# A change to a kernel

A Trainium2 kernel in raw Bass. Each change is traced through the code before it is run; then its result is given, and at the end why.

## The inputs

From the reference program:

~~~python
D_MODEL = 1024
BATCH = 1
SEQ = 512
DEPTH = 2
HEAD_DIM = 64
N_Q_HEADS = 8
N_KV_HEADS = 2
ATTN_WIDTH = N_Q_HEADS * HEAD_DIM
KV_WIDTH = N_KV_HEADS * HEAD_DIM
LRU_HEADS = 4
LRU_WIDTH = LRU_HEADS * HEAD_DIM
CONV_GROUPS = 4
CONV_WIDTH = CONV_GROUPS * HEAD_DIM
MIX_WIDTH = ATTN_WIDTH + LRU_WIDTH + CONV_WIDTH
IN_SPLITS = (ATTN_WIDTH, KV_WIDTH, KV_WIDTH, LRU_WIDTH, LRU_WIDTH, CONV_WIDTH, CONV_WIDTH, CONV_WIDTH)
IN_PROJ_WIDTH = sum(IN_SPLITS)
WINDOW = 128
BLOCK = 128
LRU_CONV_K = 4
SHORT_CONV_K = 3
LRU_C = 8.0
D_FF = ((8 * D_MODEL // 3 + 127) // 128) * 128
N_SUBLAYERS = 3
N_MOD = 3 * N_SUBLAYERS
EPS = 1e-6
NEG_INF = -1e30
GRID_W = 64
CTX_LEN = 256
N_MIXERS = 4
QBLOCK = 128
ROPE_BASE = 10000.0
LN_EPS = 1e-5
RMS_EPS = 1e-6
NEG_INF_2 = -1e30
DEEPNORM_ALPHA = (2.0 * DEPTH) ** 0.25
DEEPNORM_BETA = (8.0 * DEPTH) ** -0.25
MLA_HEADS = 16
MLA_NOPE_DIM = 64
MLA_ROPE_DIM = 32
MLA_V_DIM = 64
MLA_Q_LORA = 384
MLA_KV_LORA = 256
NA_HEADS = 16
NA_ROWS = 8
def setup_inputs(seed=0):
    out = dict(first_inputs(seed))
    for name, value in second_inputs(seed + 1).items():
        if name != "x":
            out[name + "_2"] = value
    return out
def setup_inputs(seed=0):
    import zlib
    import numpy as np
    out = dict(_drawn_inputs(seed))
    spreads = {}
    factors = {'attn_sinks': 2.971,
     'lru_gate_a_b': 8.0,
     'lru_gate_x_b': 8.0,
     'g_final': 2.831,
     'ctx_2': 5.454,
     'ada_b_2': 8.0,
     'ffn_conv_b_2': 37.583,
     'mla_q_norm_2': 8.0,
     'mla_kv_norm_2': 8.0,
     'mla_w_qb_2': 4.497,
     'na_rpb_2': 64.0}
    for name, (base, spread) in spreads.items():
        noise = np.random.default_rng([zlib.crc32(name.encode()), seed]).standard_normal(out[name].shape)
        drawn = base * np.exp(spread * noise) if base else spread * noise
        out[name] = jnp.asarray(drawn.astype(out[name].dtype))
    for name, factor in factors.items():
        out[name] = (out[name] * factor).astype(out[name].dtype)
    return out
~~~

## The kernel

This version passes the check below. Parts that the changes do not touch are left out, as marked.

~~~python
import numpy as np
import concourse.bass as bass
from concourse import mybir
F32 = mybir.dt.float32
F32R = mybir.dt.float32r
ACT = mybir.ActivationFunctionType
ALU = mybir.AluOpType
AX_X = mybir.AxisListType.X
ds = bass.ds
P = 128
D = 1024
S = 512
C = 256
KD = D // P
DEPTH = 2
FF = 2816
FC = FF // P
# ... lines 18 to 25 left out
NQ, HD = 8, 64
# ... lines 27 to 36 left out
PER = 4
# ... lines 38 to 40 left out
ROWS = S // GRID
# ... lines 42 to 45 left out
        self.at = {}
# ... lines 47 to 53 left out
        self.eng, self.sem, self.n = eng, sem, 0
# ... lines 55 to 62 left out
    def loop(self, count, per, body, unroll=0):
# ... lines 64 to 78 left out
    return [
        ("c", rows(a["c"], "a (k q) -> (a k) q")),
        ("c_2", rows(a["c_2"], "a (k q) -> (a k) q")),
        ("c_ctx", rows(a["c_ctx_2"], "(k q) -> k q")),
        ("b_mod", rows(a["b_mod"], "l (k q) -> (l k) q")),
        ("ada_b", rows(a["ada_b_2"], "l (k q) -> (l k) q")),
        ("g_norm", rows(a["g_norm"], "l s (k q) -> (l s k) q")),
        ("g_final", rows(a["g_final"], "(k q) -> k q")),
        ("ln1_g", rows(a["ln1_g_2"], "l (k q) -> (l k) q")),
        ("ln1_b", rows(a["ln1_b_2"], "l (k q) -> (l k) q")),
        ("ln2_g", rows(a["ln2_g_2"], "l (k q) -> (l k) q")),
        ("ln2_b", rows(a["ln2_b_2"], "l (k q) -> (l k) q")),
        ("fconv_w", rows(a["ffn_conv_w_2"], "l t (k q) -> (l t k) q")),
        ("fconv_b", rows(a["ffn_conv_b_2"], "l (k q) -> (l k) q")),
        ("lconv_w", rows(a["lru_conv_w"], "l t (k q) -> (l t k) q")),
        ("lconv_b", rows(a["lru_conv_b"], "l (k q) -> (l k) q")),
        ("gate_a_b", rows(a["lru_gate_a_b"], "l (k q) -> (l k) q")),
        ("gate_x_b", rows(a["lru_gate_x_b"], "l (k q) -> (l k) q")),
        ("lam", rows(a["lru_lambda"], "l (k q) -> (l k) q")),
        ("sconv_w", rows(a["sc_conv_w"], "l t (k q) -> (l t k) q")),
        ("q_norm", rows(a["mla_q_norm_2"], "l (k q) -> (l k) q")),
        ("kv_norm", rows(a["mla_kv_norm_2"], "l (k q) -> (l k) q")),
    ]
def weight_panels(w):
    return w.rearrange("(k p) n -> p k n", p=P)
def gu_step(w, half, norm_first, gemv=None, lanes=1, conv=None, N=S, ctx=False):
    k0, n = HALVES[half]
# ... lines 106 to 112 stand in the diff
SUMS = {None: {}, "ln": {}, "square": dict(squared=KD, square_summed=1), "mean": dict(mean_summed=1)}
HT = S // 2
def tail_of(step):
    return [KD - 1] if step["kind"] == "dn" else [KD - 2, KD - 1]
def squares_before_tail(n):
    return dict(squared=KD - n, pre_summed=1)
def ctx_in_of(i, j):
    return ((0,), (1, 2), (3,), (4, 5), (6,), (7,), (), ())[2 * i + j]
def dn_step(w, half, gate, gemv=None, lanes=1, N=S, ctx=False, sums=None, turns_rows=False, ctx_in=None):
    k0, nk = HALVES[half]
    wp = weight_panels(w)
    return dict(kind="dn", iters=KD // 2, shapes=[(nk, P)] * 2, nk=nk, gate=gate, gemv=gemv, lanes=lanes, N=N, ctx=ctx, sums=sums, turns_rows=turns_rows, ctx_in=ctx_in,
                dma=lambda i, j: [(None, wp[:, k0:k0 + nk, ds(j * P + i * (2 * P), P)])],
                totals=dict(down0=KD // 2, down1=KD // 2, **(squares_before_tail(1) if sums == "square" else SUMS[sums]),
                            **(dict(hc_tr=KD // 2, hc_in=KD // 2) if turns_rows else {}), **(dict(h_full=KD, h_hi=KD, h_ready=KD) if ctx_in else {})))
def proj_step(dma, gate, ctx_gate=None, sums=None, order=tuple(range(KD))):
    return dict(kind="proj", iters=2, shapes=[(KD, 2 * P)] * 2, gate=gate, ctx_gate=ctx_gate, sums=sums, order=order, N=S, ctx=False,
                dma=dma, totals=dict(proj0=2, proj1=2, **(squares_before_tail(2) if sums == "square" else SUMS[sums])))
def mods_of(l):
    m, cm = (lambda k: 2 * G_ADA + l * 2 * ADA_PANELS + k * KD), (lambda k: CTX_COL + l * 2 * ADA_PANELS + k * KD)
    return mods_step(G_ADA + (l + 1) * ADA_PANELS, [(m(0), m(6), m(0)), (cm(0), cm(6), m(0))], None,
                     plus=[(m(1), None), (m(4), None), (cm(1), None), (cm(4), None)])
def plan_block2(a, col, last_dn):
    steps = []
    for l in range(DEPTH):
        m = lambda k: 2 * G_ADA + l * 2 * ADA_PANELS + k * KD
        cm = lambda k: CTX_COL + l * 2 * ADA_PANELS + k * KD
        wo = weight_panels((a["mla_w_o_2"] if l == 0 else a["na_w_o_2"])[0])
        w_gu, w_dn = a["ffn_w_in_2"][l], a["ffn_w_out_2"][l]
        conv = (col["fconv_w"] + l * 3 * 2 * FC, col["fconv_b"] + l * 2 * FC)
        ln = lambda n, p: col[f"ln{n}_{p}"] + l * KD
        if l == 0:
            steps += [rms_step((m(1), m(0)), last_dn, None, g=col["g_final"]),
                      mla_in_step(a), mla_step(a),
                      dict(kind="gather", ctx=True, totals=dict(h_hi=KD + 1, h_ready=1 + KD // 2, oc_low=KD // 2)),
                      dict(kind="alpha", ctx=True, totals={})]
        else:
            steps += [dict(na_step(a), before=steps[-1])]
        steps += [dict(proj_step(lambda i, j, wo=wo: [(None, wo[:, :, ds(j * 2 * P + i * (4 * P), 2 * P)])], m(2),
# ... lines 152 to 154 left out
        ln_c = [] if l else [dict(norm_step("ln_x", ln(1, "g"), ln(1, "b"), N=C, ctx=True, then=(cm(4), cm(3)), dst="c1"), inside=True)]
        steps += [gu_step(w_gu, 0, True, conv=conv), *ln_c, dict(dn_step(w_dn, 0, m(5)), inner=ln_c[0] if ln_c else None, update=ln_x1),
                  gu_step(w_gu, 1, False, conv=conv), dn_step(w_dn, 1, m(5), sums="ln" if l else "mean")]
        if l == 1:
            steps += [end_step(steps[-1], a["ln2_g_2"][l:l + 1, :], a["ln2_b_2"][l:l + 1, :])]
        else:
            m1, cm1 = (lambda k: m(k) + 2 * ADA_PANELS), (lambda k: cm(k) + 2 * ADA_PANELS)
            ln_x = dict(norm_step("ln_x", ln(2, "g"), ln(2, "b"), fused=True, then=(m1(1), m1(0))), inside=True)
            ln_x["totals"].update(r_made=1, x_scaled=KD)
            steps += [dict(gu_step(w_gu, 0, True, conv=conv, N=C, ctx=True), inner=ln_x), ln_x, dict(dn_step(w_dn, 0, cm(5), N=C, ctx=True), inner=ln_x),
                      gu_step(w_gu, 1, False, conv=conv, N=C, ctx=True),
                      dn_step(w_dn, 1, cm(5), N=C, ctx=True, sums="mean"),
                      dict(norm_step("ln_x", ln(2, "g"), ln(2, "b"), N=C, ctx=True, then=(cm1(1), cm1(0)), fused=True, dst="ch"), late=True)]
    return steps
def mla_in_step(a):
# ... lines 170 to 175 left out
    return dict(kind="mla_in", iters=1, shapes=[(KD, hi - lo) for lo, hi in spans] + [(KD, P)],
                dma=dma,
                totals=dict(low_out=4, low_sq=5, low_sum=2, low_dev=2, low_made=2, low_spread=2, low_full=5, low_hi=5, low_lo=5,
                            pe_rot=1, pe_key=1, rope_in=48))
def mla_step(a):
# ... lines 181 to 183 left out
    def dma(i, j):
        w, per, first, second = ((wq, DQ, NOPE, ROPE), (wkv, P, NOPE, HD))[j]
# ... lines 186 to 190 left out
    return dict(kind="mla", iters=n, shapes=[(3, PER * DQ), (2, PER * P)], dma=dma,
                totals=dict(fill_made=11 * n, fill_out=11 * n, q_rot=n,
# ... lines 193 to 200 left out
def na_step(a):
# ... lines 202 to 208 left out
    return dict(kind="na", iters=1, shapes=[(KD, 2 * P)] * len(NA_PANELS), dma=dma,
                totals=dict(fill_made=na_made(32), fill_out=33, bias_in0=PER // 2 * n * 16 * ROWS, bias_in1=PER // 2 * n * 16 * ROWS,
# ... lines 211 to 243 left out
def norm_step(mode, A, B=None, N=S, ctx=False, dst="h", then=None, fused=False):
# ... lines 245 to 253 left out
    if mode in ("rms_x", "ln_x"):
        tot.update(x_new=KD)
    if mode in ("rms_h", "mod_h") or then:
        tot.update(h_full=KD, h_hi=KD, h_ready=KD)
    return dict(kind="norm", mode=mode, A=A, B=B, N=N, ctx=ctx, dst=dst, then=then, fused=fused, totals=tot)
def rms_step(then, tail, mods, g=None):
    n = 0 if tail is None else len(tail_of(tail))
    tot = dict(deviation=2, r_made=2, r_spread=2, h_full=2 * KD, h_hi=2 * KD, h_ready=2 * KD)
# ... lines 262 to 265 left out
    return dict(kind="rms", then=then, tail=tail, mods=mods, g=g, totals=tot)
def ln_step(tail, A, B, then):
    tot = dict(half_used=1, half_added=1, mean_summed=2, centred=2 * KD, squared=2 * KD, square_summed=2, deviation=2, r_made=2, r_spread=2,
# ... lines 269 to 271 left out
    return dict(kind="ln", tail=tail, A=A, B=B, then=then, totals=tot)
def end_step(tail, g, b):
    return dict(kind="end", tail=tail, affine=(g, b),
                totals=dict(half_used=1, half_added=1, row_tr=8, row_copied=8, mean_made=2, row_squared=4, deviation=2, o_out=4, affine_in=32))
def mods_step(need, lo, hi, plus=(), half=()):
    return dict(kind="mods", need=need, spans=[(lo, hi, lo)] if isinstance(lo, int) else lo, plus=plus, half=half, totals={})
def plan_block1(a, col):
    steps = [dict(kind="prologue", gemvs=range(PROLOGUE), totals=dict(c_turned=1, row_tile=7, row_col=7, x_tr=KD, x_in=KD, c_act=1, rows_squared=4, vector_done=len(BY_VECTOR) - 1))]
# ... lines 280 to 285 left out
        before = steps[-1] if l else None
# ... lines 287 to 310 left out
def mixer_step(a, l):
# ... lines 312 to 323 left out
    return dict(kind="mixer", iters=1, shapes=[(KD, 2 * P)] * 8, dma=dma, l=l, w=a["w_in"][l],
                totals=dict(in_evac=13, mix_fill=5, lconv=2, gates_mm=2, gates_r=2, gates_i=2, lru_t=1, lru_m=1, lru_q=1, lru_a=1, lru_s=1, v_turned=1, v_in=1,
# ... lines 326 to 336 left out
def build(nc, a, out):
    rows = vector_rows(a)
    col, at = {}, 0
# ... lines 340 to 345 left out
    PLAN = plan_block1(a, col)
    PLAN = PLAN + plan_block2(a, col, PLAN[-1])
    ctx_panels = []
    n_panels, n_gemvs, group_first, raw_count, raw_user = 0, 0, [], [0] * 4, [None] * 4
    for st in PLAN:
# ... lines 351 to 384 left out
    streams = [st for st in PLAN if st["shapes"]]
    for before, st in zip(streams, streams[1:]):
        st["cols_before"] = before["kind"] == "gu" and before["conv"] is not None
    for st, following in zip(streams, streams[1:] + [None]):
        st["following"] = following
    for before, st in zip(PLAN, PLAN[1:]):
        st["pre"] = before if before["kind"] in ("rms", "ln") else None
    totals = Counts()
    for st in PLAN:
# ... lines 394 to 409 left out
    h_hi = sb("h_hi", [P, KD * S], F32R)
    h_lo = sb("h_lo", [P, KD * S], F32R)
    raw = sb("raw", [P, 2, 2048])
    w_hi = sb("w_hi", [P, 2, 2048], F32R)
    w_lo = sb("w_lo", [P, 2, 2048], F32R)
# ... lines 415 to 418 left out
    hid_hi = sb("hid_hi", [P, 12 * S], F32R)
    hid_lo = sb("hid_lo", [P, 12 * S], F32R)
# ... lines 421 to 523 left out
    ps_all = nc.alloc_psum_tensor("ps_all", [P, 8, S], F32)
    ps_g, ps_u, ps_d = ps_all[:, 0:2, :], ps_all[:, 2:4, :], ps_all[:, 4:6, :]
# ... lines 526 to 543 left out
    sem = {n: nc.alloc_semaphore(n) for n in names}
# ... lines 545 to 554 left out
    def proj_rows(st, k, s=slice(0, S)):
# ... lines 556 to 566 left out
    def tail_bank(t, k, h):
        bank = (5, 4)[h] if t["kind"] == "dn" else (2, 4)[h] + k - (KD - 2)
# ... lines 569 to 571 left out
    def w_view(t, slot, shape):
        nk, n = shape
        return t[:, slot, 0:nk * n].rearrange("p (k n) -> p k n", n=n)
    def ahead(st, i, j, last):
        per = len(st["shapes"])
# ... lines 577 to 604 left out
        per = 16 * sum(st["n_dma"][j % 2::2])
# ... lines 606 to 610 left out
    def _(sp):
        def load_panel(st, i, j):
# ... lines 613 to 615 left out
                sp.wait_ge(sem["panel_used"], ctx_first)
            elif in_parts(st):
                sp.wait_ge(sem["w_split_lo"], st["raw_at"][i, j][2] + 1)
            elif isinstance(i, int) and i == 0 and j < 2:
                if st["p0"]:
                    sp.wait_ge(sem["w_split_lo"], st["raw_before"][j] + 1)
            else:
                sp.wait_ge(sem["w_split_lo"], number(st, i, j) - 1)
# ... lines 624 to 656 left out
        for st in PLAN:
# ... lines 658 to 668 left out
            elif st["kind"] == "mixer":
# ... lines 670 to 675 left out
                for m, name in enumerate(("lru_gate_a_w", "lru_gate_x_w")):
                    for h in range(4):
# ... lines 678 to 681 left out
                        sp.dma_start(gate_w[q:q + HD, m, h // 2, q:q + HD], a[name][l, h]).then_inc(sem["misc_in"], 16)
# ... lines 683 to 691 left out
            elif st["kind"] == "na":
# ... lines 693 to 708 left out
                sp.wait_ge(sem["product"], b["product"])
# ... lines 710 to 730 left out
                sp.wait_ge(sem["panel_used"], st["tail"]["p0"])
# ... lines 732 to 769 left out
    def _(pool):
# ... lines 771 to 775 left out
        def split_lo(target):
# ... lines 777 to 779 left out
            if in_parts(st):
                pool.wait_ge(sem["w_part_hi"], number(st, i, j) + 1 - ctx_first)
                nc.gpsimd.tensor_tensor(part_view(w_lo, st, j, 0), raw_part(st, i, j, 0), part_view(w_hi, st, j, 0).bitcast(F32), ALU.subtract).then_inc(sem["w_part_lo"], 1)
                pool.wait_ge(sem["w_split_hi"], number(st, i, j) + 1)
                nc.gpsimd.tensor_tensor(part_view(w_lo, st, j, 1), raw_part(st, i, j, 1), part_view(w_hi, st, j, 1).bitcast(F32), ALU.subtract).then_inc(sem["w_split_lo"], 1)
# ... lines 785 to 792 left out
            ins.then_inc(sem["w_split_lo"], 1)
        def h_low(b, n, k, N, full, to):
            hi, lo = to
            pool.wait_ge(sem["h_hi"], b["h_hi"] + n + 1)
# ... lines 797 to 800 left out
        for st in PLAN:
# ... lines 802 to 811 left out
                    pool.wait_ge(sem["h_hi"], b["h_hi"] + n + 1)
# ... lines 813 to 889 left out
            nc.scalar.activation(h_hi[:, half(k, h)], scaled[:, n % 2, :], ACT.Identity, bias=modc[:, c0:c0 + 1]).then_inc(sem["h_hi"], 1)
# ... lines 891 to 917 left out
            nc.scalar.activation(h_hi[:, half(k, h)], scaled[:, n % 2, :], ACT.Identity, bias=lbs_col[:, k:k + 1]).then_inc(sem["h_hi"], 1)
# ... lines 919 to 963 left out
    def mixer_act(st, b, act, split_hi):
# ... lines 965 to 967 left out
            act.wait_ge(sem["panel_used"], st["p0"] + j + 1)
# ... lines 969 to 978 left out
                act.wait_ge(sem["panel_used"], st["p0"] + j + 1)
# ... lines 980 to 999 left out
        def first_copy(h):
# ... lines 1001 to 1003 left out
            nc.scalar.activation(att_t[:, h % 2, :, 0:HD], ps_d[:, 0, :].rearrange("p (t q) -> p t q", q=HD), ACT.Copy).then_inc(sem["at_pt0"], 1)
# ... lines 1005 to 1014 left out
            nc.scalar.activation(mix_rows(k)[0], mixed(k), ACT.Copy).then_inc(sem["h_hi"], 1)
# ... lines 1016 to 1078 left out
            act.wait_ge(sem["panel_used"], st["p0"] + j + 1)
# ... lines 1080 to 1087 left out
        act.wait_ge(sem["panel_used"], st["p0"] + 4)
# ... lines 1089 to 1106 left out
    def mla_act(st, b, act, split_hi):
# ... lines 1108 to 1111 left out
                act.wait_ge(sem["panel_used"], st["p0"] + 2 * i + 2)
# ... lines 1113 to 1147 left out
        def copy(u, g):
# ... lines 1149 to 1153 left out
            nc.scalar.activation(half_t(n, g, 0, t), ps_all[:, 4, 0:t * HD].rearrange("p (t q) -> p t q", q=HD), ACT.Copy).then_inc(sem["copied0"], 1)
# ... lines 1155 to 1161 left out
            act.wait_ge(sem["panel_used"], st["p0"] + 2 * PASSES)
            act.wait_ge(sem["s_kept"], b["s_kept"] + 2 * k + 1)
            nc.scalar.activation(lat_hi[:, k * S:(k + 1) * S], o_lat[:, k, :], ACT.Copy).then_inc(sem["h_hi"], 1)
        for name, bank in (("q_rope", 2), ("q_even", 0), ("q_ctx_even", 3), ("k_even", 6), ("k_ctx_even", 4)):
# ... lines 1166 to 1168 left out
        for name, bank in (("v_first", 7), ("v_second", 5), ("v_ctx", 6)):
# ... lines 1170 to 1187 left out
    def na_act(st, b, act, split_hi):
# ... lines 1189 to 1194 left out
                act.wait_ge(sem["panel_used"], st["p0"] + na_panel(parts[-1]) + 1)
# ... lines 1196 to 1223 left out
        def copy(u):
# ... lines 1225 to 1227 left out
            nc.scalar.activation(half_nt(u, 0), ps_all[:, 4, :].rearrange("p (u q) -> p u q", q=HD), ACT.Copy).then_inc(sem["copied0"], 1)
# ... lines 1229 to 1234 left out
            nc.scalar.activation(h_hi[:, k * S:(k + 1) * S], on_lat[:, k, :], ACT.Copy).then_inc(sem["h_hi"], 1)
        for f, bank in enumerate(NA_BANKS):
# ... lines 1237 to 1257 left out
    def _(act):
        ch = Chain(act, sem["act_chain"])
        def split_first(target):
# ... lines 1261 to 1264 left out
                act.wait_ge(sem["panel_used"], n - 1)
            else:
                act.wait_ge(sem["part_used"], n - 1 - ctx_first)
            nc.scalar.activation(part_view(w_hi, st, j, 0), raw_part(st, i, j, 0), ACT.Copy).then_inc(sem["w_part_hi"], 1)
        def split_second(target):
            st, i, j = target
            act.wait_ge(sem["panel_used"], number(st, i, j) - 1)
            nc.scalar.activation(part_view(w_hi, st, j, 1), raw_part(st, i, j, 1), ACT.Copy).then_inc(sem["w_split_hi"], 1)
# ... lines 1273 to 1282 left out
                act.wait_ge(sem["panel_used"], number(st, i, j) - 1)
# ... lines 1284 to 1291 left out
                    act.wait_ge(sem["panel_used"], number(st, i, j) - 1)
# ... lines 1293 to 1307 left out
            nc.scalar.activation(h_hi[:, k * S:(k + 1) * S], full_t[:, k % 2, :], ACT.Identity, bias=lbs_col[:, k:k + 1]).then_inc(sem["h_hi"], 1)
# ... lines 1309 to 1314 left out
            nc.scalar.activation(dst_of(st)[0][:, k * N:(k + 1) * N], full_t[:, k % 2, 0:N], ACT.Copy).then_inc(sem["h_hi"], 1)
        for st in PLAN:
# ... lines 1317 to 1319 left out
            if st["kind"] == "prologue":
                act.wait_ge(sem["c_turned"], 1)
                nc.scalar.activation(c_col[:, :], ps_u[:, 0, 0:3 * KD], ACT.Silu).then_inc(sem["c_act"], 1)
                def x_copy(k):
                    act.wait_ge(sem["x_tr"], k + 1)
                    nc.scalar.activation(x[:, k * S:(k + 1) * S], ps_g[:, k % 2, :], ACT.Copy).then_inc(sem["x_in"], 1)
# ... lines 1326 to 1361 left out
                        nc.scalar.activation(dst_of(st)[0][:, k * N:(k + 1) * N], full_t[:, k % 2, 0:N], ACT.Copy).then_inc(sem["h_hi"], 1)
# ... lines 1363 to 1368 left out
            elif st["kind"] == "gu":
# ... lines 1370 to 1372 left out
                def high_first(i):
                    act.wait_ge(sem["first_product"], b["first_product"] + 1)
                    nc.scalar.activation(hid_hi[:, ds(i * (2 * N), N)], prod_t[:, 0, 0:N], ACT.Copy).then_inc(sem["first_hi"], 1)
                def high_second(i):
                    act.wait_ge(sem["product"], pr + i + 1)
                    nc.scalar.activation(hid_hi[:, ds(i * (2 * N) + N, N)], prod_t[:, 1, 0:N], ACT.Copy).then_inc(sem["hid_hi"], 1)
                def high(i):
                    act.wait_ge(sem["product"], pr + i + 1)
                    nc.scalar.activation(hid_hi[:, ds(i * (2 * N), 2 * N)].rearrange("p (c n) -> p c n", c=2), prod_t[:, :, 0:N],
                                         ACT.Copy).then_inc(sem["hid_hi"], 1)
                def one(i, last):
# ... lines 1384 to 1391 left out
                    act.wait_ge(sem["panel_used"], p0 + i * 2 + 1)
                    act.wait_ge(sem["product"], pr + i)
                    if st["conv"] is None:
                        nc.scalar.activation(gate_t[:, :, 0:N], ps_g[:, :, 0:N], ACT.Silu).then_inc(sem["g_read"], 1)
                        split_hi(ahead(st, i, 1, last))
                    else:
# ... lines 1398 to 1404 left out
                        nc.scalar.activation(gate_t[:, :, 0:N], gate_t[:, :, 0:N], ACT.Silu).then_inc(sem["g_read"], 1)
                        if inner and isinstance(i, int) and i == 1:
                            norm_deviation(inner)
                        if last:
# ... lines 1409 to 1412 left out
                            act.wait_ge(sem["hid_lo"], hl + i)
                            affine(0).then_inc(sem["u_first_affine"], 1)
                            high_first(i)
                            act.wait_ge(sem["panel_used"], p0 + i * 2 + 2)
# ... lines 1417 to 1424 left out
                        act.wait_ge(sem["panel_used"], p0 + i * 2 + 2)
                        act.wait_ge(sem["hid_lo"], hl + i)
# ... lines 1427 to 1439 left out
            elif st["kind"] in ("dn", "proj"):
# ... lines 1441 to 1444 left out
                def one(i, last):
                    for j in range(len(st["shapes"])):
# ... lines 1447 to 1461 left out
                            nc.scalar.activation(c0_hi[:, k * C:(k + 1) * C], ctx_t[:, k % 2, :], ACT.Copy).then_inc(sem["h_hi"], 1)
                        if turns_rows and j and isinstance(i, int) and i == 0:
                            for k in range(KD // 2):
                                act.wait_ge(sem["hc_tr"], b["hc_tr"] + k + 1)
                                nc.scalar.activation(hc[:, 2 * k * C:(2 * k + 2) * C], ps_all[:, k, :], ACT.Copy).then_inc(sem["hc_in"], 1)
# ... lines 1467 to 1490 left out
                nc.scalar.activation(lat_hi[:, (KD - 1) * S:KD * S], o_lat[:, KD - 1, :], ACT.Copy).then_inc(sem["h_hi"], 1)
                for k in range(KD):
                    nc.scalar.activation(oc_hi[:, k * C:(k + 1) * C], o_ctx[:, k, :], ACT.Copy).then_inc(sem["h_hi"], 1)
    def mixer_pe(st, b, pe, triple, first_panel):
        def weights(j):
            pe.wait_ge(sem["w_split_lo"], st["p0"] + j + 1)
            return [w_view(t, j % 2, st["shapes"][j]) for t in (w_hi, w_lo)]
        def rows_of(o, j, c):
            whi, wlo = weights(j)
# ... lines 1500 to 1515 left out
            rows_of(ps_all[:, 2 + f % 2, :], j, c).then_inc(sem["panel_used" if c else "mix_fill"], 1)
# ... lines 1517 to 1564 left out
        first_panel(st, [ps_g[:, c, :] for c in range(2)]).then_inc(sem["panel_used"], 1)
        rows_of(ps_u[:, 0, :], 1, 0)
        rows_of(ps_u[:, 1, :], 1, 1).then_inc(sem["panel_used"], 1)
# ... lines 1568 to 1573 left out
        rows_of(ps_g[:, 1, :], 2, 1).then_inc(sem["panel_used"], 1)
# ... lines 1575 to 1587 left out
    def mla_in_pe(st, b, pe, triple, first_panel, sum_half, spread_half):
# ... lines 1589 to 1602 left out
        for j in range(4):
            pe.wait_ge(sem["w_split_lo"], st["p0"] + j + 1)
            if j >= 2:
                pe.wait_ge(sem["low_out"], b["low_out"] + j - 1)
            whi, wlo = (w_view(t, j % 2, st["shapes"][j]) for t in (w_hi, w_lo))
            if j == 0:
                pe.wait_ge(sem["h_ready"], st["pre"]["base"]["h_ready"])
# ... lines 1610 to 1617 left out
                first_panel(st, [bank for bank, c0, c1, c in plans[j]]).then_inc(sem["panel_used"], 1)
# ... lines 1619 to 1633 left out
            ins.then_inc(sem["panel_used"], 1)
# ... lines 1635 to 1638 left out
    def proj_part(st, pe, triple, c, k):
        whi, wlo = (w_view(t, 0, st["shapes"][0]) for t in (w_hi, w_lo))
        cc = slice(c * P, (c + 1) * P)
        return triple(ps_all[:, FILL_BANKS[c], :], whi[:, k, cc], wlo[:, k, cc], *proj_rows(st, k), k == 0, k == KD - 1)
    def mla_pe(st, b, pe, triple):
        lows = lambda k, s: [t[:, k, s] for t in (low_hi, low_lo)]
        lat, ctx_s = slice(C, T), slice(0, C)
        p0 = st["p0"]
        def chunk(o, j, cc, s, by_row=False):
            whi, wlo = (w_view(t, j, st["shapes"][j]) for t in (w_hi, w_lo))
# ... lines 1649 to 1654 left out
        def tile_of_values(o, t):
            whi, wlo = (w_view(w, 1, st["shapes"][1]) for w in (w_hi, w_lo))
# ... lines 1657 to 1661 left out
        def fill(i, name, bank):
# ... lines 1663 to 1666 left out
            if name == "q_rope":
                pe.wait_ge(sem["w_split_lo"], p0 + 2 * i + 1)
# ... lines 1669 to 1677 left out
            elif name in ("k_even", "k_odd"):
                if name == "k_even":
                    pe.wait_ge(sem["w_split_lo"], p0 + 2 * i + 2)
# ... lines 1681 to 1684 left out
                chunk(ps[:, 0:C], 0, cols(1), ctx_s).then_inc(sem["panel_used"], 1)
# ... lines 1686 to 1690 left out
            ins.then_inc(sem["panel_used" if name == "k_odd" else "fill_made"], 1)
# ... lines 1692 to 1720 left out
        def turn(u, g):
# ... lines 1722 to 1726 left out
            for t in range(blocks):
                for kh in range(2):
                    for qh in range(2):
                        rows_, keys_ = slice(qh * HD, (qh + 1) * HD), slice(kh * HD, (kh + 1) * HD)
# ... lines 1731 to 1763 left out
        for u in range(U):
# ... lines 1765 to 1779 left out
            for c, k in LAT_FILLS.get(u, ()):
                pe.wait_ge(sem["fill_out"], b["fill_out"] + outs_upto(PASSES - 1, "k_odd"))
                pe.wait_ge(sem["w_split_lo"], st["following"]["p0"] + 1)
# ... lines 1783 to 1788 left out
    def na_pe(st, b, pe, triple, sum_squares):
        p0 = st["p0"]
        def fill(f, bank):
# ... lines 1792 to 1794 left out
            for m, part in enumerate(parts):
                panel = na_panel(part)
                pe.wait_ge(sem["w_split_lo"], p0 + panel + 1)
                whi, wlo = (w_view(t, panel % 2, st["shapes"][panel]) for t in (w_hi, w_lo))
# ... lines 1799 to 1814 left out
                    ins.then_inc(sem["panel_used"], 1)
# ... lines 1816 to 1835 left out
        def turn(u):
# ... lines 1837 to 1839 left out
            for g in range(2):
                for t in range(4):
                    for kh in range(2):
                        for qh in range(2):
                            rows_, keys_ = slice(qh * HD, (qh + 1) * HD), slice(kh * HD, (kh + 1) * HD)
# ... lines 1845 to 1863 left out
        for f, bank in enumerate(NA_BANKS):
# ... lines 1865 to 1873 left out
        for u in range(NA_ALL):
# ... lines 1875 to 1879 left out
            for c, k in NA_PROJ.get(u, ()):
                pe.wait_ge(sem["fill_out"], b["fill_out"] + 33)
                pe.wait_ge(sem["w_split_lo"], st["following"]["p0"] + 1)
# ... lines 1883 to 1891 left out
    def _(pe):
# ... lines 1893 to 1909 left out
        def turn_rows(b):
            pe.wait_ge(sem["c_rows_in"], 16)
            pe.wait_ge(sem["product"], b["product"])
# ... lines 1913 to 1918 left out
        def prologue_pe(st):
# ... lines 1920 to 1935 left out
            nc.tensor.transpose(ps_u[:, 0, 0:3 * KD], c_in[:, :], ident[0:3 * KD, 0:3 * KD]).then_inc(sem["c_turned"], 1)
# ... lines 1937 to 1956 left out
        def sums_of(st, b, i, name, last=False):
# ... lines 1958 to 1987 left out
        def sum_half(st, h):
# ... lines 1989 to 1992 left out
            for m, k in enumerate([0] + ks):
# ... lines 1994 to 2004 left out
        def rms_pe(st):
# ... lines 2006 to 2009 left out
            pe.wait_ge(sem["w_split_lo"], last + 1)
            name = tail_name(tail)
            pe.wait_ge(sem[f"{name}1"], b[f"{name}1"] - 1)
            whi, wlo = (w_view(t, 1, tail["shapes"][1]) for t in (w_hi, w_lo))
# ... lines 2014 to 2017 left out
            for h in range(2):
                if h and dn:
                    pe.wait_ge(sem["down0"], b["down0"])
                for n, k in enumerate(order):
                    m = [t[:, half(k, h)] for t in (hid_hi, hid_lo)] if dn else mix_rows(k, slice(h * HT, (h + 1) * HT))
                    for c, out_k in enumerate(outs):
                        cc = slice(c * P, (c + 1) * P)
                        ins = triple(tail_bank(tail, out_k, h), whi[:, k, cc], wlo[:, k, cc], *m, n == 0, n == len(order) - 1)
# ... lines 2026 to 2031 left out
                ins.then_inc(sem["panel_used" if h else "half_used"], 1)
        def ln_pe(st):
# ... lines 2034 to 2036 left out
            pe.wait_ge(sem["w_split_lo"], last + 1)
# ... lines 2038 to 2041 left out
            whi, wlo = (w_view(t, 1, tail["shapes"][1]) for t in (w_hi, w_lo))
            for h in range(2):
                if h:
                    pe.wait_ge(sem["proj0"], b["proj0"])
                for c in range(2):
                    cc = slice(c * P, (c + 1) * P)
                    for k in range(KD):
                        m = proj_rows(tail, k, slice(h * HT, (h + 1) * HT))
                        ins = triple(ps_all[:, (2, 4)[h], c * HT:(c + 1) * HT], whi[:, k, cc], wlo[:, k, cc], *m, k == 0, k == KD - 1)
# ... lines 2051 to 2065 left out
                ins.then_inc(sem["panel_used" if h and tail["ctx_gate"] is None else "half_used"], 1)
# ... lines 2067 to 2071 left out
        def end_pe(st):
# ... lines 2073 to 2076 left out
            pe.wait_ge(sem["w_split_lo"], tail["p0"] + 2 * tail["iters"])
# ... lines 2078 to 2082 left out
            whi, wlo = (w_view(t, 1, tail["shapes"][1]) for t in (w_hi, w_lo))
            for h in range(2):
                for k in range(nk):
                    m = [t[:, half(k, h)] for t in (hid_hi, hid_lo)]
                    ins = triple(ps_all[:, 2 + h, 0:HT], whi[:, k, :], wlo[:, k, :], *m, k == 0, k == nk - 1)
# ... lines 2088 to 2097 left out
                ins.then_inc(sem["panel_used" if h else "half_used"], 1)
# ... lines 2099 to 2101 left out
        def ln_squares(st, h):
# ... lines 2103 to 2106 left out
            for t in range(2):
                for q in range(2):
                    tok = slice(h * HT + t * P + q * HD, h * HT + t * P + (q + 1) * HD)
                    for k in range(KD):
                        ins = nc.tensor.matmul(ln_stats[h][q * HD:(q + 1) * HD, t:t + 1], squares[:, k, tok], mean_m[:, 0:1], start=(k == 0), stop=(k == KD - 1))
# ... lines 2112 to 2117 left out
        def first_panel(st, banks, j=0):
            pre = st["pre"]
            nb = pre["base"]
            whi, wlo = (w_view(t, j, st["shapes"][j]) for t in (w_hi, w_lo))
            for h in range(2):
                for k in range(KD):
                    n = h * KD + k
                    mhi, mlo = (t[:, half(k, h)] for t in (h_hi, h_lo))
                    outs = [b_[:, h * HT:(h + 1) * HT] for b_ in banks]
                    pe.wait_ge(sem["h_hi"], nb["h_hi"] + n + 1)
                    for c, o in enumerate(outs):
                        cc = slice(c * P, (c + 1) * P)
                        nc.tensor.matmul(o, whi[:, k, cc], mhi, start=(k == 0), stop=False)
                        nc.tensor.matmul(o, wlo[:, k, cc], mhi, start=False, stop=False)
                    if pre["kind"] == "ln" and pre["tail"]["ctx_gate"] is not None and h == 0:
                        tail_hi, tail_lo = (w_view(t, 1, pre["tail"]["shapes"][1]) for t in (w_hi, w_lo))
                        for c, kk in CTX_TAIL[k]:
                            cc, ctx = slice(c * P, (c + 1) * P), [t[:, kk * C:(kk + 1) * C] for t in (oc_hi, oc_lo)]
                            ins = triple(ps_mod[:, c * C:(c + 1) * C], tail_hi[:, kk, cc], tail_lo[:, kk, cc], *ctx, kk == 0, kk == KD - 1)
                        if (1, KD - 1) in CTX_TAIL[k]:
                            ins.then_inc(sem["panel_used"], 1)
                    pe.wait_ge(sem["h_ready"], nb["h_ready"] + n + 1)
                    for c, o in enumerate(outs):
                        ins = nc.tensor.matmul(o, whi[:, k, c * P:(c + 1) * P], mlo, start=False, stop=(k == KD - 1))
                    if pre["kind"] == "ln":
                        if n == KD - 4:
                            ln_squares(pre, 1)
                        if n == KD - 2:
                            ln_spread(pre, 1)
                        continue
                    if pre["tail"] and st["kind"] != "mla_in" and n == 1:
                        sum_half(pre, 1)
                    if pre["tail"] and st["kind"] != "mla_in" and n == 4:
                        spread_half(pre, 1)
            return ins
        def triple(o, whi, wlo, mhi, mlo, first, last):
            nc.tensor.matmul(o, whi, mhi, start=first, stop=False)
            nc.tensor.matmul(o, whi, mlo, start=False, stop=False)
            return nc.tensor.matmul(o, wlo, mhi, start=False, stop=last)
        pe.wait_ge(sem["consts"], 4)
        for st in PLAN:
            b = st["base"]
            kind = st["kind"]
            if kind == "prologue":
                prologue_pe(st)
            elif kind == "rms":
                rms_pe(st)
            elif kind == "ln":
                ln_pe(st)
            elif kind == "end":
                end_pe(st)
            elif kind == "norm" and (st.get("late") or st.get("inside")):
                continue
            elif kind == "norm" and st["mode"] != "mod_h":
                if "mean_summed" in st["totals"]:
                    sum_means(st)
                if st["mode"] == "ln_x":
                    pe.wait_ge(sem["centred"], b["centred"] + KD)
                if "squared" in st["totals"]:
                    sum_squares(st)
# ... lines 2178 to 2184 stand in the diff
                        else:
                            pe.wait_ge(sem["w_split_lo"], p0 + i * 2 + j + 1)
                        if st is streams[2]:
                            pe.wait_ge(sem["hc_in"], KD // 2)
                        read = ("g_read", "product")[j]
                        pe.wait_ge(sem[read], b[read] + i)
                        whi, wlo = (w_view(t, j, st["shapes"][j]) for t in (w_hi, w_lo))
                        if st["pre"] and isinstance(i, int) and i == 0 and j == 0:
                            first_panel(st, [bank[:, c, :] for c in range(2)]).then_inc(sem["panel_used"], 1)
                            continue
                        if st["conv"] is not None and last and j == 1:
                            for c in range(2):
                                cc = slice(c * P, (c + 1) * P)
                                for k in range(KD):
                                    if st["ctx"] and k == KD // 2:
                                        if c:
                                            ins.then_inc(sem["part_used"], 1)
                                        else:
                                            pe.wait_ge(sem["w_split_lo"], p0 + i * 2 + j + 1)
                                    m = [t[:, k * N:(k + 1) * N] for t in ((c1_hi, c1_lo) if st["ctx"] else (h_hi, h_lo))]
                                    ins = triple(bank[:, c, 0:N], whi[:, k, cc], wlo[:, k, cc], *m, k == 0, k == KD - 1)
                                ins.then_inc(sem["panel_used" if c else "u_first"], 1)
                            continue
                        for k in range(KD):
                            if st["wait_h"] and j == 0 and not st["pre"]:
                                pe.wait_ge(sem["h_ready"], b["h_ready"] - KD + k + 1)
                            if st["ctx"] and k == KD // 2:
                                ins.then_inc(sem["part_used"], 1)
                                pe.wait_ge(sem["w_split_lo"], p0 + i * 2 + j + 1)
                            m = [t[:, k * N:(k + 1) * N] for t in ((c1_hi, c1_lo) if st["ctx"] else (h_hi, h_lo))]
                            for c in range(2):
                                cc = slice(c * P, (c + 1) * P)
                                ins = triple(bank[:, c, 0:N], whi[:, k, cc], wlo[:, k, cc], *m, k == 0, k == KD - 1)
                        ins.then_inc(sem["panel_used"], 1)
                        if inner and j == 1 and isinstance(i, int) and i == 0:
                            pe.wait_ge(sem["centred"], inner["base"]["centred"] + KD)
                            sum_squares(inner)
                if st["pre"] and st["conv"] is not None:
# ... lines 2223 to 2226 left out
                elif st["pre"]:
# ... lines 2228 to 2234 left out
            elif kind == "dn":
                N, p0, nk = st["N"], st["p0"], st["nk"]
                inner = st.get("inner")
                def first_two():
                    views = [[w_view(t, j, st["shapes"][j]) for t in (w_hi, w_lo)] for j in range(2)]
                    def row(j, k):
                        whi, wlo = views[j]
                        m = [t[:, k * N:(k + 1) * N] for t in (hid_hi, hid_lo)]
                        return triple(ps_d[:, j, 0:N], whi[:, k, :], wlo[:, k, :], *m, k == 0, k == nk - 1)
                    for j in range(2):
                        pe.wait_ge(sem["w_part_lo"], p0 + j + 1 - ctx_first)
                        pe.wait_ge(sem[f"down{j}"], b[f"down{j}"])
                        for k in range(nk - 2 if j == 0 else nk // 2):
                            if j == 0 and k % 2 == 0:
                                pe.wait_ge(sem["hid_lo"], b["hid_lo"] - (nk - k) // 2 + 1)
                            if j == 0 and k == nk // 2:
                                pe.wait_ge(sem["w_split_lo"], p0 + 1)
# ... lines 2252 to 2256 left out
                    pe.wait_ge(sem["hid_lo"], b["hid_lo"])
                    row(0, nk - 1).then_inc(sem["panel_used"], 1)
                    pe.wait_ge(sem["w_split_lo"], p0 + 2)
                    for k in range(nk // 2, nk):
                        ins = row(1, k)
                    ins.then_inc(sem["panel_used"], 1)
                def one(i, last):
                    if st["ctx"] and isinstance(i, int) and i == 0:
                        first_two()
                        return
                    for j in range(2):
                        if st["ctx"]:
                            pe.wait_ge(sem["w_part_lo"], p0 + i * 2 + j + 1 - ctx_first)
                        else:
                            pe.wait_ge(sem["w_split_lo"], p0 + i * 2 + j + 1)
                        pe.wait_ge(sem[f"down{j}"], b[f"down{j}"] + i)
                        whi, wlo = (w_view(t, j, st["shapes"][j]) for t in (w_hi, w_lo))
                        for k in range(nk):
                            if j == 0 and k % 2 == 0:
                                if st["cols_before"] and k == nk - 2:
                                    pe.wait_ge(sem["first_lo"], b["first_lo"])
                                else:
                                    pe.wait_ge(sem["hid_lo"], b["hid_lo"] - (nk - k) // 2 + 1)
                            elif j == 0 and st["cols_before"] and k == nk - 1:
                                pe.wait_ge(sem["hid_lo"], b["hid_lo"])
                            if st["ctx"] and k == nk // 2:
                                ins.then_inc(sem["part_used"], 1)
                                pe.wait_ge(sem["w_split_lo"], p0 + i * 2 + j + 1)
                            m = [t[:, k * N:(k + 1) * N] for t in (hid_hi, hid_lo)]
                            ins = triple(ps_d[:, j, 0:N], whi[:, k, :], wlo[:, k, :], *m, k == 0, k == nk - 1)
                        ins.then_inc(sem["panel_used"], 1)
# ... lines 2288 to 2292 left out
                    if st["turns_rows"] and isinstance(i, int) and i == 0:
# ... lines 2294 to 2308 left out
            elif kind == "proj":
                p0 = st["p0"]
                def one(i):
                    for j, bank in enumerate((ps_g, ps_u)):
                        pe.wait_ge(sem["w_split_lo"], p0 + i * 2 + j + 1)
                        pe.wait_ge(sem[f"proj{j}"], b[f"proj{j}"] + i)
                        whi, wlo = (w_view(t, j, st["shapes"][j]) for t in (w_hi, w_lo))
                        tail = st["sums"] == "ln" and i == 1 and j == 1
                        for n, k in enumerate(() if tail else st["order"]):
# ... lines 2318 to 2324 left out
                            for c in range(2):
                                if i == 0 and j == 0 and (c, k) in st.get("filled", ()):
                                    continue
                                cc = slice(c * P, (c + 1) * P)
                                ins = triple(proj_bank(st, i, j, c), whi[:, k, cc], wlo[:, k, cc], *m, n == 0, n == KD - 1)
                        if tail and st["ctx_gate"] is not None:
                            break
                        if st["ctx_gate"] is not None:
                            for c in range(2):
                                cc = slice(c * P, (c + 1) * P)
                                for k in range(KD):
# ... lines 2336 to 2339 left out
                                    ins = triple(ps_d[:, j, c * C:(c + 1) * C], whi[:, k, cc], wlo[:, k, cc], *m, k == 0, k == KD - 1)
                        ins.then_inc(sem["panel_used"], 1)
# ... lines 2342 to 2377 left out
                dve.wait_ge(sem["panel_used"], tail["p0"] + 2 * tail["iters"])
# ... lines 2379 to 2397 left out
            dve.wait_ge(sem["h_hi"], b["h_hi"] + n + 1)
# ... lines 2399 to 2435 left out
                dve.wait_ge(sem["panel_used"], tail["p0"] + 4)
# ... lines 2437 to 2461 left out
            dve.wait_ge(sem["h_hi"], b["h_hi"] + n + 1)
# ... lines 2463 to 2470 left out
            dve.wait_ge(sem["panel_used"], tail["p0"] + 4)
# ... lines 2472 to 2500 left out
                dve.wait_ge(sem["panel_used"], tail["p0"] + 2 * tail["iters"])
# ... lines 2502 to 2539 left out
        ins = nc.vector.tensor_tensor(squares[:, 0, :], squares[:, 0, :], squares[:, k, :], ALU.add)
# ... lines 2541 to 2544 left out
    def mixer_dve(st, b, dve, ch):
# ... lines 2546 to 2580 left out
        def soften(u):
# ... lines 2582 to 2590 left out
            if nh == 0:
                ch.step(V.scalar_tensor_tensor(a_[:, :, 0, P:2 * P], s_[:, :, 0, P:2 * P], HD ** -0.5, bias[:, :, P:2 * P], ALU.mult, ALU.add))
                V.scalar_tensor_tensor(a_[:, :, 1, :], s_[:, :, 1, :], HD ** -0.5, bias, ALU.mult, ALU.add).then_inc(sem["at_s_read"], 1)
# ... lines 2594 to 2596 left out
            else:
                ch.step(V.scalar_tensor_tensor(a_[:, :, 0, :], s_[:, :, 0, :], HD ** -0.5, bias, ALU.mult, ALU.add))
                V.scalar_tensor_tensor(a_[:, :, 1, :], s_[:, :, 1, :], HD ** -0.5, bias, ALU.mult, ALU.add).then_inc(sem["at_s_read"], 1)
# ... lines 2600 to 2611 left out
        def copy(h):
# ... lines 2613 to 2615 left out
            V.tensor_copy(att_t[:, h % 2, :, HD:P], ps_d[:, 1, :].rearrange("p (t q) -> p t q", q=HD)).then_inc(sem["at_pt1"], 1)
# ... lines 2617 to 2652 left out
            dve.wait_ge(sem["h_hi"], b["h_hi"] + n + 1)
# ... lines 2654 to 2682 left out
    def last_columns(st, b, i, dve, ch):
# ... lines 2684 to 2688 left out
        def low(c):
            dve.wait_ge(sem[made[c][2]], upto(made[c][2]))
            cols = slice(i * (2 * N) + c * N, i * (2 * N) + (c + 1) * N)
            V.tensor_tensor(hid_lo[:, cols], prod_t[:, c, 0:N], hid_hi[:, cols].bitcast(F32), ALU.subtract).then_inc(sem[made[c][3]], 1)
        for c in range(2):
            affine, product = made[c][:2]
# ... lines 2695 to 2697 left out
            if c == 0:
                dve.wait_ge(sem["g_read"], b["g_read"] + i + 1)
            V.tensor_tensor(prod_t[:, c, 0:N], gate_t[:, c, 0:N], prod_t[:, c, 0:N], ALU.mult).then_inc(sem[product], 1)
# ... lines 2701 to 2723 left out
    def mla_dve(st, b, dve, ch):
# ... lines 2725 to 2741 left out
        def copy(u, g):
# ... lines 2743 to 2747 left out
            V.tensor_copy(half_t(n, g, 1, t), ps_all[:, 5, 0:t * HD].rearrange("p (t q) -> p t q", q=HD)).then_inc(sem["copied1"], 1)
# ... lines 2749 to 2771 left out
    def na_dve(st, b, dve, ch):
# ... lines 2773 to 2788 left out
        def copy(n):
# ... lines 2790 to 2792 left out
            V.tensor_copy(half_nt(n, 1), ps_all[:, 5, :].rearrange("p (u q) -> p u q", q=HD)).then_inc(sem["copied1"], 1)
# ... lines 2794 to 2796 left out
        for u in range(NA_ALL):
# ... lines 2798 to 2802 left out
            if u >= NA_ALL - 2:
                k = KD - NA_ALL + u
                dve.wait_ge(sem["h_hi"], b["h_hi"] + k + 1)
                V.tensor_tensor(h_lo[:, k * S:(k + 1) * S], on_lat[:, k, :], h_hi[:, k * S:(k + 1) * S].bitcast(F32), ALU.subtract).then_inc(sem["na_low"], 1)
    @block.vector
    def _(dve):
# ... lines 2809 to 2904 left out
        for st in PLAN:
# ... lines 2906 to 2961 left out
            elif kind == "gu":
                N, p0, hh, inner = st["N"], st["p0"], b["hid_hi"], st.get("inner")
                per_g, start = gemv_steps(st), list(n_gemv)
                def one(i, last):
# ... lines 2966 to 2971 left out
                    dve.wait_ge(sem["g_read"], b["g_read"] + i + 1)
                    dve.wait_ge(sem["panel_used"], p0 + i * 2 + 2)
                    dve.wait_ge(sem["hid_hi"], hh + i)
                    other = ps_u[:, :, 0:N] if st["conv"] is None else prod_t[:, :, 0:N]
                    nc.vector.tensor_tensor(prod_t[:, :, 0:N], gate_t[:, :, 0:N], other, ALU.mult).then_inc(sem["product"], 1)
                    dve.wait_ge(sem["hid_hi"], hh + i + 1)
                    w = ds(i * (2 * N), 2 * N)
                    nc.vector.tensor_tensor(hid_lo[:, w].rearrange("p (c n) -> p c n", c=2), prod_t[:, :, 0:N],
                                            hid_hi[:, w].rearrange("p (c n) -> p c n", c=2).bitcast(F32), ALU.subtract).then_inc(sem["hid_lo"], 1)
# ... lines 2981 to 3127 left out
~~~

## The check

Each version is built for the chip and then run in the instruction-level simulator with its race detector on. The run must end, and the outputs must be finite and agree with the reference within bounds. A version can fail by a data race, a semaphore race, a deadlock, NaN or inf, wrong values, a read of memory that it has not written, or a refusal by the build. The simulator fills memory that was never written with NaN and refuses most reads of bytes that still belong to an earlier tile.

## Change 1, to the kernel above

~~~diff
--- before.py
+++ after.py
@@ -106,7 +106,7 @@
     wp = weight_panels(w)
     return dict(kind="gu", iters=n // 2, shapes=[(KD, 2 * P)] * 2, n=n, wait_h=norm_first, gemv=gemv, lanes=lanes, conv=conv, k0=k0, N=N, ctx=ctx,
                 dma=lambda i, j: [(None, wp[:, :, ds((j if conv is None else 1 - j) * FF + k0 * P + (i * 2 if j else i) * (P if j else 2 * P), 2 * P)])],
-                totals=dict(g_read=n // 2, product=n // 2, hid_hi=n // 2, hid_lo=n // 2,
+                totals=dict(g_read=n // 2, product=n // 2, hid_hi=n // 2, hid_lo=n // 2, halves_made=0 if conv is not None else 2 * (n // 2 - norm_first),
                             g_affine=n // 2 if conv is not None else 0, g_conv=n // 2 if conv is not None else 0,
                             u_affine=n // 2 if conv is not None else 0,
                             **(dict(u_first=1, u_first_affine=1, first_product=1, first_hi=1, first_lo=1) if conv is not None else {})))
@@ -2178,7 +2178,32 @@
             elif kind == "gu":
                 N, p0 = st["N"], st["p0"]
                 inner = st.get("inner")
+                def by_row_halves(i):
+                    views = [[w_view(t, j, st["shapes"][j]) for t in (w_hi, w_lo)] for j in range(2)]
+                    rows_ = [slice(t * HD, (t + 1) * HD) for t in range(2)]
+                    if st is streams[2]:
+                        pe.wait_ge(sem["hc_in"], KD // 2)
+                    for swapped in range(2):
+                        for j, bank in enumerate((ps_g, ps_u)):
+                            if not swapped:
+                                read = ("g_read", "product")[j]
+                                pe.wait_ge(sem["w_split_lo"], p0 + i * 2 + j + 1)
+                                pe.wait_ge(sem[read], b[read] + i)
+                            else:
+                                pe.wait_ge(sem["halves_made"], b["halves_made"] + 2 * (i - st["wait_h"]) + j + 1)
+                            whi, wlo = views[j]
+                            for k in range(KD):
+                                mhi, mlo = (t[:, k * N:(k + 1) * N] for t in (h_hi, h_lo))
+                                for n, (wt, m) in enumerate(((whi, mhi), (whi, mlo), (wlo, mhi))):
+                                    for t in range(2):
+                                        c = 1 - t if swapped else t
+                                        ins = nc.tensor.matmul(bank[:, c, 0:N], wt[rows_[t], k, c * P:(c + 1) * P], m[rows_[t], :],
+                                                               start=(swapped == 0 and k == 0 and n == 0), stop=(swapped == 1 and k == KD - 1 and n == 2))
+                            ins.then_inc(sem["panel_used" if swapped else "halves_made"], 1)
                 def one(i, last):
+                    if st["conv"] is None and not (st["pre"] and isinstance(i, int) and i == 0):
+                        by_row_halves(i)
+                        return
                     for j, bank in enumerate((ps_g, ps_u)):
                         if st["ctx"]:
                             pe.wait_ge(sem["w_part_lo"], p0 + i * 2 + j + 1 - ctx_first)
~~~

### Trace

1. The diff, hunk by hunk.
- Hunk 1, `gu_step` totals: adds the count `halves_made`, 0 for conv steps and `2 * (n // 2 - norm_first)` otherwise. It is a new semaphore name with a new base `b["halves_made"]`.
- Hunk 2, PE `gu` branch: adds `by_row_halves(i)`. It reads `w_hi`/`w_lo` slots 0 and 1 and `h_hi`/`h_lo` in 64-partition halves, and writes `ps_g` (banks 0, 1) and `ps_u` (banks 2, 3). It waits on `hc_in`, `w_split_lo`, `g_read`, `product` and `halves_made`, and increments `halves_made` and `panel_used`.
- Hunk 2, `one`: non-conv steps go to `by_row_halves`, except trip 0 of a step with `pre`.

2. The new semaphore. `sem = {n: nc.alloc_semaphore(n) for n in names}` must hold `halves_made`. The lines that form `names` and `base` are left out. The printed `totals = Counts()` loop over `PLAN` is where the new key enters the counts. It takes one semaphore more.

3. Which steps take the path. Every `gu_step` call in `plan_block2` passes `conv=conv`, so only first-block steps can have `conv is None`. The `ctx` steps all have conv, so dropping the `w_part_lo` and `part_used` lines removes nothing, and `(h_hi, h_lo)` is the right moving operand with N = 512. `plan_block1` is mostly left out.

4. Removed wait `h_ready`. The old line is `if st["wait_h"] and j == 0 and not st["pre"]`. Question: can a non-conv step have `wait_h` without `pre`? `pre` is set when the step before is `rms` or `ln`. With `pre`, trip 0 still runs `first_panel`, which waits `h_hi` and `h_ready` up to `n + 1 = 16` on the PE queue ahead of trip 1. The new total subtracts `norm_first`, which matches `wait_h` going with `pre`. The plan lines that decide it are left out. The `inner` block goes too, but `inner` is printed only on conv steps.

5. Counts of `halves_made`, base B. With `wait_h` true and `pre`, trip 0 takes the old path.
- Trip 1 increments to B+1 and B+2 and waits `B + 2*(1-1) + j + 1` = B+1 and B+2.
- Trip 3 waits B+5 and B+6, after increments 5 and 6.
- With FC = 22 and `hid_hi` holding 12 chunks, a half of 12 gives 6 trips. The last trip waits B+9 and B+10, and the total is `2*(6-1)` = 10.
- With `wait_h` false and 5 trips, trip 0 waits B+1 and B+2, trip 4 waits B+9 and B+10, and the total is 10.

Each value is met by one increment from one engine, attached to a matmul issued earlier on the same queue. Counts and totals agree, so these waits cannot stall. A symbolic `i` minus a bool is the same kind of arithmetic as `p0 + i * 2 + j + 1`.

6. Row tiles inside one pass. Pass `swapped = 0`, j = 0: t = 0 reads partitions 0 to 63 and writes bank 0, and t = 1 reads partitions 64 to 127 and writes bank 1. The Trainium skill, "TensorE: Matmul & The Clock Gate", states that the row position follows the operands' start partition, and that matmuls in distinct row groups run concurrently. The Trainium skill, "PSUM — Partial Sum Buffer", warns that different row tiles writing one bank at once collide and need software synchronisation. Within a pass each bank has one row tile: 24 matmuls each, k = 0..7, n = 0..2. Both operands start at the same partition, 0 or 64, and the output is 128 partitions by 512 fp32, one bank.

7. Row tiles across passes in one trip. The order is s0j0 (bank 0 from tile 0, bank 1 from tile 64), s0j1 (banks 2, 3), s1j0 (bank 1 from tile 0, bank 0 from tile 64), s1j1 (bank 3 from tile 0, bank 2 from tile 64). Question: is tile 0's write to bank 1 held until tile 64's has finished? s1j0 waits `halves_made` at the value incremented by the last matmul of s0j0, and s1j1 waits for the last matmul of s0j1. The increment sits on t = 1 only. The t = 0 matmul into bank 0 carries none, but the TensorE page states that matmuls complete in program order, so one increment on the last tile is sound. That closes bank 0 and bank 2 as well.

8. Row tiles across trips. Trip i+1, s0j0 writes bank 0 from tile 0 after tile 64 wrote it in s1j0. It waits `g_read >= b + i + 1`, incremented by the Silu of `ps_g` after `act.wait_ge(sem["panel_used"], p0 + i * 2 + 1)`, which is s1j0's increment. For j = 1, `product >= b + i + 1` follows `dve.wait_ge(sem["panel_used"], p0 + i * 2 + 2)`. Both readers are therefore finished and both earlier writers complete. The same chains cover trip 1 after a full-array trip 0. The following `dn` step writes its products to `ps_d`, banks 4 and 5, which this code does not touch.

9. Accumulation. `start` is set for `swapped == 0, k == 0, n == 0` on both t, each in its own bank, across all four quadrants. No later matmul of the trip has `start`, so s1 adds onto set bits. Bank c receives rows c in s0 and rows 1−c in s1, with weight columns `c * P:(c + 1) * P` both times. The three products `(whi, mhi), (whi, mlo), (wlo, mhi)` equal `triple`. The full 128-row contraction is formed, and only the fp32 summation order changes. `stop` falls on the last matmul of each bank.

10. Deadlock from holding both weight slots. s0j1 now needs `w_split_lo >= p0 + 2i + 2` before `panel_used` reaches `p0 + 2i + 1`. With panel number m = p0 + 2i + 1, the printed ACT split waits `panel_used >= m - 1` = p0 + 2i, given by the previous trip. The danger is its place in ACT order. After `g_read` of trip i, ACT runs `split_hi(ahead(st, i, 1, last))`. `ahead` is left out. The slot count fixes a bound: SP waits `w_split_lo >= number - 1` and two slots exist, so the scheme splits panel m+2 once m is used. The line just before the `panel_used` wait (1384 to 1391) is not printed. If `ahead(st, i, j)` is one panel on, the earlier call in trip i splits panel (i, 1) before the `panel_used` wait and the later one splits (i+1, 0). If it is two on, panel (i, 1) was split in trip i−1. In both readings panel (i, 1) is split before ACT waits on `panel_used >= p0 + 2i + 1`. No printed line makes a cycle.

11. Slot reuse and `product`. `panel_used` for panel j increments after its last weight read in s1, so overwriting `w_hi`/`w_lo` stays ordered. s0j1 waits `product >= b + i`, which depends on trip i−1 only. With `h_hi`, later writers follow `panel_used`, still incremented on the last reader.

12. Weighing. No printed line yields a certain fault. The riskiest new access is tile 0's write into bank 1 (and tile 64's into bank 0) at the start of the swapped pass, closed by `pe.wait_ge(sem["halves_made"], b["halves_made"] + 2 * (i - st["wait_h"]) + j + 1)` together with in-order matmul completion. Remaining risk lies in unprinted lines: the split order on ACT and Pool, and the `names` list. The forecast is a pass.

Verdict before the run: it passes the check (chance of passing: 66 in 100).

### Result

The version passed the check. It also gave the right result on a Trainium2 chip.

## Why change 1 passed

A near version failed with a data race:

~~~text
PsumBankConflict: PSUM bank conflict (core 0): PE WRITE(ps_all) and the earlier PE WRITE(ps_all) both use PSUM bank 1, partitions 0-31, and nothing orders them: the earlier instruction is PE instruction #316 and engine PE is only synchronized with PE instructions through #268. PSUM collision: two Tensor Engine matmuls from different row tiles (stationary operands at SBUF partitions 64 and 0, tiling mode 64x128) write the same PSUM bank quadrant (partitions 0-127 and 0-127) without ordering. The PE array runs different row tiles of one tiling mode concurrently; on trn2 this is NRT error 1004 (PSUM_COLLISION) at 4 or more fp32 columns per matmul and silently wrong sums at 1-2 columns.
[cut]
~~~

From that version to this one:

~~~diff
--- before.py
+++ after.py
@@ -107,5 +107,5 @@
     return dict(kind="gu", iters=n // 2, shapes=[(KD, 2 * P)] * 2, n=n, wait_h=norm_first, gemv=gemv, lanes=lanes, conv=conv, k0=k0, N=N, ctx=ctx,
                 dma=lambda i, j: [(None, wp[:, :, ds((j if conv is None else 1 - j) * FF + k0 * P + (i * 2 if j else i) * (P if j else 2 * P), 2 * P)])],
-                totals=dict(g_read=n // 2, product=n // 2, hid_hi=n // 2, hid_lo=n // 2,
+                totals=dict(g_read=n // 2, product=n // 2, hid_hi=n // 2, hid_lo=n // 2, halves_made=0 if conv is not None else 2 * (n // 2 - norm_first),
                             g_affine=n // 2 if conv is not None else 0, g_conv=n // 2 if conv is not None else 0,
                             u_affine=n // 2 if conv is not None else 0,
@@ -2190,4 +2190,6 @@
                                 pe.wait_ge(sem["w_split_lo"], p0 + i * 2 + j + 1)
                                 pe.wait_ge(sem[read], b[read] + i)
+                            else:
+                                pe.wait_ge(sem["halves_made"], b["halves_made"] + 2 * (i - st["wait_h"]) + j + 1)
                             whi, wlo = views[j]
                             for k in range(KD):
@@ -2198,6 +2200,5 @@
                                         ins = nc.tensor.matmul(bank[:, c, 0:N], wt[rows_[t], k, c * P:(c + 1) * P], m[rows_[t], :],
                                                                start=(swapped == 0 and k == 0 and n == 0), stop=(swapped == 1 and k == KD - 1 and n == 2))
-                            if swapped:
-                                ins.then_inc(sem["panel_used"], 1)
+                            ins.then_inc(sem["panel_used" if swapped else "halves_made"], 1)
                 def one(i, last):
                     if st["conv"] is None and not (st["pre"] and isinstance(i, int) and i == 0):
~~~

The change could most easily break at the start of the swapped pass. With `c = 1 - t if swapped else t`, the row tile at partition 0 writes bank 1 of `ps_g`, which the tile at partition 64 wrote in the unswapped pass; banks 0, 2 and 3 change hands likewise. The message states the rule that step 6 gave: row tiles of one tiling mode run concurrently, and two of them writing one bank quadrant without ordering collide.

The order comes from `ins.then_inc(sem["panel_used" if swapped else "halves_made"], 1)` and `pe.wait_ge(sem["halves_made"], b["halves_made"] + 2 * (i - st["wait_h"]) + j + 1)`. The increment sits on the last matmul of pass j, and matmuls complete in program order, as step 7 noted.

The near version has no `halves_made` increment and no such wait, and its run names bank 1 and tiles 64 and 0. A pass holds 8 × 3 × 2 = 48 matmuls, and 316 − 268 = 48, so #316 is likely the last matmul of the unswapped `ps_g` pass. The later write is likely the first swapped matmul, with the 48 `ps_u` matmuls between them; queue order was not accepted. The passing kernel's `triple` used all 128 rows, one tile. The near version on a chip: not run.

The trace in hindsight. Step 7 decided it: it named tile 0's write to bank 1 after tile 64's and closed it with the `halves_made` wait, the pair of tiles and the bank in the near version's message. The counts of step 5 recount: B+9 and B+10 on the last trip, total 10. Steps 2, 3, 4 and 10 rested on left-out lines (`names`, `plan_block1`, `ahead`), and the half sizes 12 and 10 in step 5 were inferred. The pass does not confirm the half sizes, but it settles the rest: the semaphore was allocated, dropping the `h_ready` wait raised no race, and needing both weight slots before `panel_used` made no deadlock.

To carry over. When a change splits a matmul into row tiles of one tiling mode that later write each other's PSUM bank, list for every bank which tile writes it in each pass, and check that each handover has a semaphore wait that follows, directly or through another engine, from the last matmul of the earlier pass, or an explicit drain. Order on the PE queue, even with other matmuls in between, does not stand in for that wait.
